# A change to a kernel

A Trainium2 kernel in raw Bass. Each change is traced through the code before it is run; then its result is given, and at the end why.

## The inputs

From the reference program:

~~~python
D_MODEL = 1024
BATCH = 1
SEQ = 512
DEPTH = 2
BRANCH_W = D_MODEL // 2
N_BRANCHES = 3
POOL_WINDOWS = (2, 4, 8, 16)
POOL_GROUPS = 4
POOL_GROUP_W = BRANCH_W // POOL_GROUPS
RET_HEADS = 4
RET_HEAD_DIM = BRANCH_W // RET_HEADS
RET_CHUNK = 128
ROPE_BASE = 10000.0
RWKV_HEAD_DIM = 64
RWKV_HEADS = BRANCH_W // RWKV_HEAD_DIM
RWKV_W_LORA = 64
RWKV_A_LORA = 64
RWKV_SHIFT_W = 3 * BRANCH_W + RWKV_W_LORA + RWKV_A_LORA
IN_SPLIT_SIZES = (BRANCH_W, BRANCH_W, BRANCH_W, BRANCH_W, BRANCH_W, BRANCH_W,
                  RWKV_SHIFT_W, BRANCH_W, N_BRANCHES * D_MODEL)
D_IN = sum(IN_SPLIT_SIZES)
NORM_EPS = 1e-6
RET_NORM_EPS = 1e-5
RWKV_NORM_EPS = 64e-5
DEPTH_2 = 1
HEAD_DIM = 64
N_HEADS_DIL = 8
N_HEADS_FOX = 8
D_DIL = N_HEADS_DIL * HEAD_DIM
D_FOX = N_HEADS_FOX * HEAD_DIM
D_MIX = D_DIL + D_FOX
D_IN_2 = 3 * D_DIL + 3 * D_FOX + N_HEADS_FOX
DILATED_BRANCHES = ((128, 1), (512, 4), (2048, 16))
SEG = 128
BLOCK_Q = 128
N_BUCKETS = 32
MAX_DISTANCE = 2048
def setup_inputs(seed=0):
    out = dict(first_inputs(seed))
    for name, value in second_inputs(seed + 1).items():
        if name != "x":
            out[name + "_2"] = value
    return out
def setup_inputs(seed=0):
    import zlib
    import numpy as np
    out = dict(_drawn_inputs(seed))
    spreads = {}
    factors = {'ret_norm_g': 3.015,
     'rwkv_w2': 4.266,
     'rwkv_a0': 3.454,
     'rwkv_ln_w': 3.297,
     'rwkv_ln_b': 8.0,
     'out_norm_dil_2': 3.667,
     'out_norm_fox_2': 2.961,
     'ffn_norm_2': 3.028,
     'b_router_group_2': 4.818,
     'b_router_expert_2': 8.0,
     'final_norm_2': 2.722}
    for name, (base, spread) in spreads.items():
        noise = np.random.default_rng([zlib.crc32(name.encode()), seed]).standard_normal(out[name].shape)
        drawn = base * np.exp(spread * noise) if base else spread * noise
        out[name] = __import__('jax').numpy.asarray(drawn.astype(out[name].dtype))
    for name, factor in factors.items():
        out[name] = (out[name] * factor).astype(out[name].dtype)
    return out
~~~

## The kernel

This version passes the check below. Parts that the changes do not touch are left out, as marked.

~~~python
import math
from contextlib import ExitStack
import numpy as np
import concourse.bass as bass
from concourse import mybir
F32 = mybir.dt.float32
FR = mybir.dt.float32r
I32 = mybir.dt.int32
ALU = mybir.AluOpType
ACT = mybir.ActivationFunctionType
AX_X = mybir.AxisListType.X
P = 128
T = 512
NT = T // P
D = 1024
KD = D // P
W = 512
CW = W // P
LAYERS = 2
RET_H, RET_D = 4, 128
RW_H, RW_D = 8, 64
WINDOWS = (2, 4, 8, 16)
RMS_EPS = 1e-6
RET_EPS = 1e-5
# ... lines 25 to 31 stand in the diff
NEG = -1e30
DIL_ROW = T + P
BUCKETS, MAX_DISTANCE = 32, 2048
DILATIONS, SEG = (1, 4, 16), 128
# ... lines 36 to 42 left out
CHUNK = KD * P
RING = 3
FIRST, LAYER_B = {}, 0
for _n, _w in [("r", CW), ("wl", 1), ("k", CW), ("lora", 1), ("v", CW), ("pu", CW), ("pg", CW), ("pool_w", 1),
               ("retq", CW), ("retk", CW), ("retv", CW), ("rg", CW), ("tg", CW), ("merge", KD // 2 * 9), ("wo", KD)]:
    FIRST[_n] = LAYER_B
# ... lines 49 to 55 left out
_names = [("pool_scale", 4), ("ret_norm_g", 4), ("mu", 13), ("w0", 4), ("a0", 4),
# ... lines 57 to 61 left out
_names = [("c", 8), ("norm_g", LAYERS * 8), ("b_ada", LAYERS * 24), ("final_g", 8), ("attn_norm", 8), ("out_norm", 8), ("ffn_norm", 8), ("w_f", KD * 8), ("w_route", KD * 36), ("b_route", 1),
          ("b_forget", 1), ("rel", 8)]
GCOL, NGLOB = {}, 0
# ... lines 65 to 71 stand in the diff
for _n, _w in _names:
    CCOL[_n] = (NCONST, NCONST + _w)
    NCONST += _w
def constants():
    i = np.arange(P)
    row, col = i[:, None], i[None, :]
    out = np.zeros((P, NCONST), np.float32)
    def put(name, a):
        out[:, CCOL[name][0]:CCOL[name][1]] = a
    put("ident", np.eye(P))
    put("blk64", row // RW_D == col // RW_D)
    put("mean", np.full((P, P), 1.0 / D))
    put("ones", np.ones((P, P)))
# ... lines 85 to 92 stand in the diff
                                    for g in log_gamma], 1))
    put("ret_q", np.concatenate([np.exp(g * (col + 1.0)) + 0 * row for g in log_gamma], 1))
    put("ret_k", np.stack([np.exp(g * (P - 1 - i)) * scale for g in log_gamma], 1))
    put("freq", (np.float32(10000.0) ** (-np.arange(64, dtype=np.float32) / np.float32(64)))[None, :])
# ... lines 97 to 104 left out
def distance_table():
# ... lines 106 to 111 left out
    count = sum(((dist >= 0) & (dist % r == 0) & (dist // r <= SEG)).astype(np.int32) for r in DILATIONS)
# ... lines 113 to 116 left out
def program(nc, ada, wstream, lparams, gparams, consts, distances, experts, last_norm, x_in, pos_in, out):
    with ExitStack() as ctx:
        one_pass = {}
        def sb(name, shape, dt=F32, split=False):
            tensor = ctx.enter_context(nc.sbuf_tensor(name, shape, dt))
            if split:
                one_pass[name] = nc.alloc_sbuf_tensor_at(name + "_r", shape, FR, offset=nc.sbuf_base - 4 * math.prod(shape[1:]))
            return tensor
        def r(a):
            return bass.AP(tensor=one_pass[a.tensor.name], offset=a.offset, ap=a.ap)
        SEM, PER, given = {}, {}, {}
# ... lines 128 to 131 left out
        def inc(ins, name, by=1):
            given[name] = given.get(name, 0) + by
            ins.then_inc(SEM[name], by)
        wmem = sb("wmem", [P, 2 * RING, CHUNK], split=True)
# ... lines 136 to 138 left out
        lpar = sb("lpar", [P, NPAR])
        gpar = sb("gpar", [P, NGLOB])
        cst = sb("cst", [P, NCONST])
        slots = sb("slots", [P, 9, CW, T], split=True)
# ... lines 143 to 150 stand in the diff
        mod = sb("mod", [P, 32])
        omm = sb("omm", [P, 13 + CW])
        e_end = sb("e_end", [P, CW, NT])
        c_act = sb("c_act", [P, KD])
        posi = sb("posi", [P, NT], I32)
        posf = sb("posf", [P, NT])
        cosT = sb("cosT", [P, NT, 64])
        sinT = sb("sinT", [P, NT, 64])
        hsum = sb("hsum", [P, 32])
        hvar = sb("hvar", [P, 32])
        slot_idx = sb("slot_idx", [P, TOP_K, NT], I32)
        tile_exp = sb("tile_exp", [P, EXTRA + 1], I32)
        dram = lambda name, shape: nc.dram_tensor(name, shape, F32).ap()
        dil_rows = dram("dil_rows", (DIL_H, P * DIL_ROW))
        x_slots = dram("x_slots", (TILES * SLOT, D))
        y_slots = dram("y_slots", (TILES * SLOT, D))
        banks = ctx.enter_context(nc.psum_tensor("banks", [P, 8, T], F32))
        def par(name, c=None):
# ... lines 169 to 173 left out
        def con(name, c=None):
            a, b = CCOL[name]
            return cst[:, a:b] if c is None else cst[:, a + c:a + c + 1]
        ident = con("ident")
        SL = [slots[:, i] for i in range(9)]
# ... lines 179 to 184 stand in the diff
        br_rwkv = X3
        rq_raw, rk_raw, rv_tok, ret_gate = X1, V_, KK, K_
# ... lines 187 to 200 left out
        def job(name, drained, k):
            jobs.append((name, drained, k))
# ... lines 203 to 216 left out
            job(f"pu{c}", "pu_ready", 1 + c)
        for c in range(CW):
# ... lines 219 to 224 stand in the diff
        for c in range(CW):
            job(f"py{c}", "pool_done", 1 + c)
        for n in range(NT):
            for h in range(RW_H):
# ... lines 229 to 241 stand in the diff
            if n < NT - 1:
                job(f"s{n}", "s_added", 1 + n)
# ... lines 244 to 277 left out
        JOB = {name: j for j, (name, _, _) in enumerate(jobs)}
        full_of = lambda name: ("bank_full", JOB[name] + 1)
        chunk_used = [full_of(f"r{c}") for c in range(CW)] + [full_of("wl")]
# ... lines 281 to 292 left out
        for s in range(RING):
            sem(f"wload{s}", 16 * LAYER_B // RING)
# ... lines 295 to 303 left out
        for name, per in (("bank_full", NJ), ("params_loaded", 16), ("x_done", 8), ("mod_ready", 1), ("omm_ready", 2), ("xsq_ready", 8), ("xsq_summed", 7),
                          ("rms_ready", 1), ("rms_sqrt", 1),
                          ("h_scaled", 8), ("h_ready", 8), ("mix_scaled", 13), ("mixed", 13), ("wl_tanh", 1),
                          ("g_ready", 4), ("a_ready", 4), ("kk_ready", 2), ("kss_ready", 4), ("kss_sqrt", 1),
                          ("k_mod", 2), ("rk_ready", 1), ("kk_unit", 2), ("bonus_ready", 4),
# ... lines 309 to 316 stand in the diff
                          ("ktail_ready", 1), ("pret_ready", 4), ("o_ready", 4), ("R_ready", 3), ("o_norm", 7),
                          ("o_sqrt", 1), ("ret_done", 4), ("gate_sig", 24), ("merged", 40),
                          ("w_high", LAYER_B - len(WHOLE)), ("w_split", LAYER_B - len(WHOLE)), ("half_used", 6), ("h_high", 8),
# ... lines 320 to 322 left out
        def landed(engine, b, base=0):
            engine.wait_ge(SEM[f"wload{b % RING}"], base + 16 * (b // RING + 1))
# ... lines 325 to 334 left out
        WEIGHED = 5
        ada_acc = [flat_ztp[:, i * 256:(i + 1) * 256] for i in range(3)]
        ada_prod = [[flat_ztp[:, (3 + 3 * i + j) * 256:(4 + 3 * i + j) * 256] for j in range(KD - WEIGHED)] for i in range(3)]
        with nc.Block() as block:
# ... lines 339 to 380 left out
                        mm = nc.tensor.matmul(banks[:, 1], con("mean"), hT[:, k, :], start=(k == 0), stop=(k == KD - 1))
# ... lines 382 to 384 left out
            def _(act):
# ... lines 386 to 389 left out
                for b in range(SETUP_B):
# ... lines 391 to 393 left out
                    for k in range(WEIGHED, KD):
                        ins = nc.scalar.activation(ada_prod[b % 3][k - WEIGHED], ada_ring[b % RING][:, k * 256:(k + 1) * 256],
                                                   ACT.Copy, scale=c_act[:, k:k + 1])
                    ins.then_inc(SEM["ada_prod"], 1)
# ... lines 398 to 402 left out
                    if 0 <= j < 2 * DIL_H:
                        act.wait_ge(SEM["dr_full"], j + 1)
                        nc.scalar.activation(dil_sb[j // 2][:, j % 2 * HALF_ROW:(j % 2 + 1) * HALF_ROW],
                                             banks[:, 4 + j % 4, 0:HALF_ROW], ACT.Copy).then_inc(SEM["dr_drained"], 1)
# ... lines 407 to 414 left out
                    if b == SETUP_B - 3:
                        act.wait_ge(SEM["first_sum"], 1)
                        nc.scalar.activation(rstd[:, :], banks[:, 1], ACT.Sqrt, bias=con("eps")).then_inc(SEM["first_root"], 1)
                act.wait_ge(SEM["dr_stored"], 16 * DIL_H)
            @block.vector
            def _(dve):
                v = nc.vector
                def rotary_angles():
# ... lines 423 to 425 left out
                    def rope(ins):
                        n_rope[0] += 1
                        ins.then_inc(SEM["rope_step"], 1)
# ... lines 429 to 446 left out
                for b in range(SETUP_B):
# ... lines 448 to 456 left out
                    for k in range(WEIGHED):
                        w_k, c_k = ada_ring[b % RING][:, k * 256:(k + 1) * 256], c_act[:, k:k + 1]
                        if k == 0:
                            ins = v.tensor_scalar(acc, w_k, c_k, None, ALU.mult)
                        else:
                            dve.wait_ge(SEM["ada_step"], (WEIGHED + 1) * b + k)
                            ins = v.scalar_tensor_tensor(acc, w_k, c_k, acc, ALU.mult, ALU.add)
                        ins.then_inc(SEM["ada_step"], 1)
# ... lines 465 to 475 left out
            def _(pool):
                for b in range(SETUP_B):
                    first, second, third = ada_prod[b % 3]
                    pool.wait_ge(SEM["ada_prod"], b + 1)
                    nc.gpsimd.tensor_tensor(first, first, second, ALU.add).then_inc(SEM["ada_pool"], 1)
                    pool.wait_ge(SEM["ada_pool"], 2 * b + 1)
                    nc.gpsimd.tensor_tensor(first, first, third, ALU.add).then_inc(SEM["ada_pool"], 1)
        with nc.Fori(0, LAYERS) as L:
# ... lines 484 to 494 stand in the diff
                def after(name, k=None):
                    pe.wait_ge(SEM[name], PER[name] if k is None else k)
                def open_bank(name):
                    j = state_["job"]
                    assert jobs[j][0] == name, (name, jobs[j])
                    if j >= 8:
                        after(*jobs[j - 8][1:])
                    state_["job"] = j + 1
                    return banks[:, j % 8]
                def full(mm):
                    inc(mm, "bank_full")
# ... lines 506 to 571 left out
                for c in range(CW):
                    o = open_bank(f"kss{c}")
                    full(nc.tensor.matmul(o, con("blk64"), X1[:, c, :], start=True, stop=True))
                project("pu")
                project("pg")
                after("rk_ready")
# ... lines 578 to 587 stand in the diff
                for n in range(NT):
                    transposes(f"tk{n}", [K_[:, c, n * P:n * P + P] for c in range(CW)])
                pool_w = whole(FIRST["pool_w"])
# ... lines 591 to 595 left out
                for n in range(NT):
                    t0 = n * P
                    for h in range(RW_H):
                        o = open_bank(f"gram{n}{h}")
                        p0, c = 64 * (h % 2), h // 2
                        for i, (lhs, rhs) in enumerate(((A_, KK), (A_, R_), (K_, KK), (K_, R_))):
                            mm = nc.tensor.matmul(o[:, i * P:i * P + P], lhs[p0:p0 + 64, c, t0:t0 + P],
# ... lines 603 to 616 stand in the diff
                                mm = nc.tensor.matmul(o[:, i * P:i * P + P], gm[:, u, 0, :], tt[:, u, :],
# ... lines 618 to 627 stand in the diff
                                    mm = nc.tensor.matmul(o[:, i * P:i * P + P], zt[:, u, :], pt[:, u, :],
                                                          start=True, stop=True)
                                full(mm)
                            o = open_bank(f"zn{n}{l}{g}")
# ... lines 632 to 650 left out
                    if n > 0:
                        for c in range(CW):
                            nc.tensor.matmul(o_y[:, c * P:c * P + P], R_[:, c, t0:t0 + P], state[:, c, :],
                                             start=(c == 0), stop=False, skip_group_check=True)
                    for h in range(RW_H):
                        cols = slice(h * 64, h * 64 + 64)
# ... lines 657 to 663 stand in the diff
                    full(mm)
                    if n < NT - 1:
                        o_s = open_bank(f"s{n}")
# ... lines 667 to 731 left out
                for cp in range(KD // 2):
                    first = FIRST["merge"] + 9 * cp
# ... lines 734 to 757 left out
                full(nc.tensor.matmul(o, con("mean"), hT[:, 0, :], start=True, stop=True))
                assert state_["job"] == NJ
            @block.scalar
            def _(act):
                def after(name, k=None):
                    act.wait_ge(SEM[name], PER[name] if k is None else k)
                def bank(name):
                    act.wait_ge(SEM["bank_full"], JOB[name] + 1)
                    return banks[:, JOB[name] % 8]
# ... lines 767 to 804 left out
                for c in range(CW):
                    inc(nc.scalar.activation(pool_u[:, c, :], bank(f"pu{c}"), ACT.Copy), "pu_ready")
                    high(FIRST["pu"] + c + RING)
                for c in range(CW):
                    inc(nc.scalar.activation(pool_gate[:, c, :], bank(f"pg{c}"), ACT.Silu), "pg_ready")
                    high(FIRST["pg"] + c + RING)
# ... lines 811 to 822 stand in the diff
                    inc(nc.scalar.activation(b_tok[:, n, :], bank(f"tb{n}"), ACT.Copy), "tok_ready")
                after("bonus_ready")
                for n in range(NT):
                    inc(nc.scalar.activation(k_tok[:, n, :], bank(f"tk{n}"), ACT.Copy), "tok_ready")
                for n in range(NT):
                    for g in range(2):
                        inc(nc.scalar.activation(tt[:, 4 * g:4 * g + 4, :].rearrange("p u t -> p (u t)"),
# ... lines 830 to 836 stand in the diff
                for z, what in ((rq_raw, "q"), (rk_raw, "k"), (rv_tok, "v")):
                    for b in range(2):
                        at = FIRST[f"ret{what}"] + 2 * b
# ... lines 840 to 865 left out
                for cp in range(KD // 2):
                    first = FIRST["merge"] + 9 * cp
# ... lines 868 to 894 left out
            def _(dve):
                v = nc.vector
                def after(name, k=None):
                    dve.wait_ge(SEM[name], PER[name] if k is None else k)
                def bank(name):
                    dve.wait_ge(SEM["bank_full"], JOB[name] + 1)
                    return banks[:, JOB[name] % 8]
                done = {}
                def step(ins, name):
                    inc(ins, name)
                    done[name] = done.get(name, 0) + 1
                    after(name, done[name])
# ... lines 907 to 951 left out
                for c in range(CW):
                    for n in range(NT):
                        t0 = n * P
                        last = v.tensor_tensor_scan(X2[:, c, t0:t0 + P], con("ones"), G_[:, c, t0:t0 + P], 0.0,
# ... lines 956 to 1003 stand in the diff
                        flat_state = state[:, :, :].rearrange("p c f -> p (c f)")
                        o = bank(f"s{n}")
# ... lines 1006 to 1010 left out
                            last = v.scalar_tensor_tensor(state[:, c, :], state[:, c, :], e_end[:, c, n:n + 1], con("blk64"),
                                                          ALU.mult, ALU.mult)
                        inc(last, "s_ready")
                        after("s_ready", n + 1)
                def head_norm(z, squares, heads, width, eps, name, sqrt_name):
                    z3 = z.rearrange("p n (h d) -> p (n h) d", d=width)
                    q3 = squares.rearrange("p n (h d) -> p (n h) d", d=width)
                    mean, var = hsum[:, 0:heads], hvar[:, 0:heads]
# ... lines 1019 to 1115 left out
            def _(pool):
                g = nc.gpsimd
                count = [0]
                def low(first, end):
                    for b in range(first, end):
                        if b not in WHOLE:
                            pool.wait_ge(SEM["w_high"], split_count(b))
                            hi, lo = chunk(b)
                            inc(g.tensor_tensor(r(lo), lo, r(hi), ALU.subtract), "w_split")
                def step(ins):
                    inc(ins, "pool_step")
                    count[0] += 1
                    pool.wait_ge(SEM["pool_step"], count[0])
                tmp = [zt.rearrange("p u t -> p (u t)")[:, i * T:i * T + T] for i in range(2)]
                fix = tt.rearrange("p u t -> p (u t)")[:, 0:16]
                low(0, FIRST["pg"])
                for i, w in enumerate(WINDOWS):
# ... lines 1133 to 1141 left out
                    step(g.tensor_tensor(fix, src[:, 0:16], con("inv_count")[:, 16 * i:16 * i + 16], ALU.mult))
                    step(g.tensor_tensor(fix, fix, u[:, 0:16], ALU.subtract))
                    step(g.tensor_scalar(src, src, 1.0 / w, None, ALU.mult))
                    step(g.tensor_tensor(u, src, u, ALU.subtract))
# ... lines 1146 to 1152 stand in the diff
          nc.all_engine_barrier()
        layer_ctx.close()
# ... lines 1155 to 1184 left out
        JOB = {name: j for j, (name, _, _) in enumerate(jobs)}
# ... lines 1186 to 1188 left out
        chunk_used = []
# ... lines 1190 to 1235 left out
        with nc.Block() as block:
            @block.sync
            def _(sp):
                def load_chunk(b):
                    name, count = chunk_used[b - RING]
                    sp.wait_ge(SEM[name], count)
                    sp.dma_start(wmem[:, b % RING], wstream[LAYERS * LAYER_B + b]).then_inc(SEM[f"wload{b % RING}"], 16)
                for b in range(RING, OUT + RING):
                    load_chunk(b)
                    if CW < b <= CW + DIL_H:
                        h = b - CW - 1
                        skew = dil_rows[h:h + 1, P - 1:P - 1 + P * (DIL_ROW - 1)].rearrange("a (p y) -> (a p) y", y=DIL_ROW - 1)
                        sp.dma_start(bias_d[h], skew[:, 0:T]).then_inc(SEM["bias_loaded"], 16)
                sp.wait_ge(SEM["zero_set"], 1)
                sp.dma_start(x_slots.rearrange("(i p) d -> p i d", p=SLOT),
                             zeros[0:SLOT].unsqueeze(1).broadcast_to([SLOT, TILES, D])).then_inc(SEM["x_zeroed"], 16)
                sp.dma_start(y_slots[EXPERTS * SLOT:TILES * SLOT].rearrange("(i p) d -> p i d", p=SLOT),
                             zeros[0:SLOT].unsqueeze(1).broadcast_to([SLOT, EXTRA, D])).then_inc(SEM["x_zeroed"], 16)
# ... lines 1254 to 1260 left out
            def _(pe):
                at = [0]
                def after(name, k):
                    pe.wait_ge(SEM[name], k)
                def open_bank(name):
                    j = at[0]
                    assert att_jobs[j][0] == name, (name, att_jobs[j])
                    if j >= RB:
                        after(*att_jobs[j - RB][1:])
                    at[0] = j + 1
                    return banks[:, j % RB]
                def full(mm):
                    mm.then_inc(SEM["att_full"], 1)
# ... lines 1274 to 1288 left out
                    mm = nc.tensor.matmul(o, con("mean"), squares_mem[:, k, :], start=(k == 0), stop=(k == KD - 1))
# ... lines 1290 to 1330 left out
                def scores(i):
                    kind, tb, h = heads[i]
                    q, k = ((qd, kd), (qf, kf))[kind]
                    p0, c, n = 64 * (h % 2), h // 2, (tb + 1) * P
# ... lines 1335 to 1406 left out
                nc.tensor.matmul(o[:, 0:NT * EXPERTS], con("gram")[:, 0:P], in_tile, start=True, stop=False, skip_group_check=True)
                full(nc.tensor.matmul(o[:, EXPERTS:(NT + 1) * EXPERTS], con("ones"), before, start=False, stop=True,
                                      skip_group_check=True))
# ... lines 1410 to 1412 left out
            def _(act):
                def after(name, k):
                    act.wait_ge(SEM[name], k)
                def bank(name):
                    act.wait_ge(SEM["att_full"], JOB[name] + 1)
                    return banks[:, JOB[name] % RB]
                def mean_root(i, name, k0):
# ... lines 1420 to 1424 left out
                    nc.scalar.activation(rstd[:, :], bank(f"ss{i}"), ACT.Sqrt, bias=con("eps")).then_inc(SEM["n_root"], 1)
                def high(b):
                    if b < ATT_B:
                        w = landed(act, b, 16 * LAYERS * LAYER_B // RING)
                        nc.scalar.activation(r(chunk(b)[0]), w, ACT.Copy).then_inc(SEM["a_high"], 1)
                nc.scalar.activation(r(w_f[:, 0]), glob("w_f"), ACT.Copy).then_inc(SEM["f_high"], 1)
# ... lines 1431 to 1434 left out
                for k in range(KD):
                    after("n_out", KD + k + 1)
                    nc.scalar.activation(r(h_hi[:, k, :]), hT[:, k, :], ACT.Copy).then_inc(SEM["hn_high"], 1)
                after("f_step", 2)
                nc.scalar.activation(f_tmp, f_tmp, ACT.Exp).then_inc(SEM["f_act"], 1)
                after("f_act", 1)
                nc.scalar.activation(f_tmp, f_tmp, ACT.Ln, bias=1.0).then_inc(SEM["f_act"], 1)
                for i, (z, what) in enumerate(((qd, "qd"), (kd, "kd"), (vd, "vd"), (qf, "qf"), (kf, "kf"), (vf, "vf"))):
                    for c in range(CW):
# ... lines 1444 to 1450 left out
                        nc.scalar.activation(dst, o, ACT.Copy).then_inc(SEM["qkv_ready"], 1)
                        if what[0] != "v" or c % 2 == 1:
                            high(CW * i + c + RING)
                for h in range(FOX_H):
                    nc.scalar.activation(neg_c[:, h, :], bank(f"nc{h}"), ACT.Copy).then_inc(SEM["nc_ready"], 1)
# ... lines 1456 to 1461 left out
                for i, (kind, tb, h) in enumerate(heads):
# ... lines 1463 to 1466 left out
                    if i >= 1:
# ... lines 1468 to 1471 left out
                        nc.scalar.activation(p_buf[j % 2][:, 0:m], bank(f"p{j}")[:, 0:m], ACT.Copy).then_inc(SEM["pt_ready"], 1)
# ... lines 1473 to 1476 left out
                nc.scalar.activation(p_buf[j % 2], bank(f"p{j}"), ACT.Copy).then_inc(SEM["pt_ready"], 1)
# ... lines 1478 to 1487 left out
                for c in range(KD):
                    o = bank(f"ot{c}")
                    nc.scalar.activation(r(h_hi[:, c, :]), o, ACT.Copy, scale=glob("out_norm", c))
                    nc.scalar.activation(oT[:, c, :], o, ACT.Copy, scale=glob("out_norm", c)).then_inc(SEM["oT_ready"], 1)
# ... lines 1492 to 1494 left out
                for name, rows, done in (("hk", h_rows, "h_tok"), ("xk", x_rows, "x_tok")):
# ... lines 1496 to 1499 left out
                    if name == "hk":
                        after("route_step", 5)
                        nc.scalar.activation(rt[:, 0, :, 0:4], rt[:, 0, :, 0:4], ACT.Exp).then_inc(SEM["route_exp"], 1)
                        after("route_step", 30)
                        nc.scalar.activation(rt[:, 4, :, 3:4], rt[:, 4, :, 2:3], ACT.Exp).then_inc(SEM["route_exp"], 1)
            @block.vector
            def _(dve):
                v = nc.vector
                count = {}
                def after(name, k):
                    dve.wait_ge(SEM[name], k)
                def bank(name):
                    dve.wait_ge(SEM["att_full"], JOB[name] + 1)
                    return banks[:, JOB[name] % RB]
                def step(ins, name):
                    ins.then_inc(SEM[name], 1)
                    count[name] = count.get(name, 0) + 1
                    after(name, count[name])
                def scale(out_, gain):
# ... lines 1519 to 1547 left out
                for n in range(NT):
                    first = 0.0 if n == 0 else f_sb[:, n * P - 1:n * P]
                    step(v.tensor_tensor_scan(f_sb[:, n * P:n * P + P], con("ones")[0:FOX_H, :], f_tmp[:, n * P:n * P + P],
                                              first, ALU.mult, ALU.add), "negc_step")
                after("bias_loaded", 16 * DIL_H)
                for i, (kind, tb, h) in enumerate(heads):
                    n = (tb + 1) * P
                    if kind:
                        after("nc_ready", h + 1)
                        bias = neg_c[:, h, 0:n]
                    else:
                        bias = bias_d[h][:, T - n:T]
# ... lines 1560 to 1585 left out
                col = lambda i, j: rt[:, i, :, j:j + 1]
# ... lines 1587 to 1626 left out
                for n in range(1, NT):
                    ins = v.tensor_tensor(where[:, n, :], where[:, n - 1, :], chosen[:, n, :], ALU.add)
                    if n < NT - 1:
                        route_op(ins)
                ins.then_inc(SEM["m_ready"], 1)
# ... lines 1632 to 1637 left out
                route_op(v.tensor_tensor_scan(incl, con("ones")[:, 0:EXPERTS], extra, 0.0, ALU.mult, ALU.add))
# ... lines 1639 to 1660 left out
            def _(pool):
                def low(first, end):
                    for b in range(first, end):
                        pool.wait_ge(SEM["a_high"], b + 1)
                        hi, lo = chunk(b)
                        nc.gpsimd.tensor_tensor(r(lo), lo, r(hi), ALU.subtract).then_inc(SEM["a_split"], 1)
# ... lines 1667 to 1669 left out
                pool.wait_ge(SEM["att_full"], JOB["vf3"] + 1)
# ... lines 1671 to 1680 left out
        rows = hT[:, :, :].rearrange("p k t -> p (k t)")
# ... lines 1682 to 1710 left out
        with nc.Block() as block:
            @block.sync
            def _(sp):
                def load_rows(b, tile):
                    sp.dma_start(xs[b], x_slots[bass.ds(tile * SLOT, SLOT)]).then_inc(SEM[f"xs_loaded{b}"], 16)
# ... lines 1716 to 1762 left out
            def _(act):
                def copy_turned(b, tile, early):
# ... lines 1765 to 1767 left out
                    nc.scalar.activation(xsT[b][:, 0:4 * SLOT], banks[:, 0, 0:4 * SLOT], ACT.Copy).then_inc(SEM["xs_act"], 1)
                def body(it, first, last):
                    for b in range(UNROLL):
# ... lines 1771 to 1780 left out
                        nc.scalar.activation(ys[b][:, halves[0]], banks[0:SLOT, 4 + (2 * b) % 4], ACT.Copy).then_inc(SEM["y_act"], 1)
# ... lines 1782 to 1806 left out
            def _(pool):
                with pool.Fori(0, ROUNDS) as it:
                    for b in range(UNROLL):
# ... lines 1810 to 1812 left out
                        pool.dma_start(y_slots[bass.ds(tile * SLOT, SLOT)], ys[b]).then_inc(SEM[f"ys_stored{b}"], 16)
# ... lines 1814 to 1824 left out
        with nc.Block() as block:
            @block.sync
            def _(sp):
                def body(i, first):
# ... lines 1829 to 1831 left out
                    sp.dma_start(xs[0], x_slots[bass.ds((i + EXPERTS) * SLOT, SLOT)]).then_inc(SEM["e_loaded"], 16)
                    sp.dma_start(gu_mem[0], experts[bass.ds(e, 1), :, 0:GU].rearrange("a p w -> (a p) w")).then_inc(SEM["e_loaded"], 16)
# ... lines 1834 to 1919 left out
def pack(i):
    f = lambda n: np.asarray(i[n])
    col = lambda a: a.reshape(-1, P).T
# ... lines 1923 to 1996 left out
~~~

## The check

Each version is built for the chip and then run in the instruction-level simulator with its race detector on. The run must end, and the outputs must be finite and agree with the reference within bounds. A version can fail by a data race, a semaphore race, a deadlock, NaN or inf, wrong values, a read of memory that it has not written, or a refusal by the build. The simulator fills memory that was never written with NaN and refuses most reads of bytes that still belong to an earlier tile. The race detector takes semaphore waits and drains, with what follows from them, as order. Queue order serves between TensorE's matmuls and transposes, except in the row-tile case below; on another engine it does not order a compute instruction's write after an earlier compute instruction's read, whatever the distance. It also counts as data races, when nothing orders them, two engines on one PSUM bank and 32-partition quadrant, reads included; two matmuls from different row tiles of one tiling mode into one bank and quadrant; and two Pool instructions in which different Q7 cores both read or both write the same 16 partitions, the cores being counted from each operand's start partition. A wait on an engine's compute instruction covers its earlier compute instructions. Most reads of SBUF or PSUM bytes last written under another tensor's name are refused, padding included.

## Change 1, to the kernel above

~~~diff
--- before.py
+++ after.py
@@ -25,7 +25,10 @@
 RW_EPS = 64e-5
 DECAY = -math.exp(-0.5)
 OFF = -DECAY * P / 2
-LEVELS = tuple(2 ** i for i in range(1, 7))
+SUB = 32
+SUBS = P // SUB
+LEVELS = (SUB, 2 * SUB)
+NL = len(LEVELS)
 FOX_H = DIL_H = 8
 HD = 64
 ATT_SCALE = HD ** -0.5
@@ -65,7 +68,7 @@
 for _n, _w in _names:
     GCOL[_n] = (NGLOB, NGLOB + _w)
     NGLOB += _w
-_names = [("ident", P), ("blk64", P), ("mean", P), ("ones", P), ("gram", W), ("lvl", 6 * P), ("lvl1", 2 * P),
+_names = [("ident", P), ("blk64", P), ("mean", P), ("ones", P), ("gram", W), ("lvl", NL * P),
           ("ret_mask", W), ("ret_q", W), ("ret_k", 4), ("freq", 64), ("inv_count", 64), ("off", 2), ("causal", P),
           ("iota", 64), ("rev", 8), ("eps", 1)]
 CCOL, NCONST = {}, 0
@@ -85,8 +88,6 @@
     strict, incl = row < col, row <= col
     put("gram", np.concatenate([strict, incl, strict, incl], 1))
     put("lvl", np.concatenate([((row // b) % 2 == 1) & (col // b == row // b - 1) for b in LEVELS], 1))
-    pair = (row % 2 == 0) & (col == row + 1)
-    put("lvl1", np.concatenate([pair, pair.T], 1))
     log_gamma = np.log1p(-(2.0 ** (-5.0 - np.arange(RET_H))))
     scale = RET_D ** -0.5
     put("ret_mask", np.concatenate([np.where(incl, np.exp(g * np.maximum(col - row, 0)), 0) * scale
@@ -143,8 +144,8 @@
         br_pool = sb("br_pool", [P, CW, T], split=True)
         gm_mem = sb("gm_mem", [P, 4096], split=True)
         ztp = sb("ztp", [P, 3, 8, P], split=True)
-        w_sb = sb("w_sb", [P, T])
-        u_sb = sb("u_sb", [P, T])
+        wu_sb = sb("wu_sb", [P, 2 * T])
+        w_sb, u_sb = wu_sb[:, 0:T], wu_sb[:, T:2 * T]
         state = sb("state", [P, CW, P], split=True)
         rstd = sb("rstd", [P, T])
         mods = sb("mods", [P, LAYERS, 32])
@@ -179,6 +180,12 @@
         R_, K_, X1, X2, X3, G_, V_, A_, KK = SL
         gm = gm_mem[:, :].rearrange("p (u k t) -> p u k t", u=8, k=4)
         zt, tt, pt = ztp[:, 0], ztp[:, 1], ztp[:, 2]
+        flat_x2 = X2.rearrange("p c t -> p (c t)")
+        dg_part = pt.rearrange("p u t -> p (u t)").rearrange("p (n h j) -> p n h j", n=NT, h=RW_H)
+        dg_rows = wu_sb[:, :].rearrange("p (i j) -> p i j", i=SUB)
+        inv_rows = flat_x2[:, 0:SUB * SUB].rearrange("p (i j) -> p i j", i=SUB)
+        inv_tmp = flat_x2[:, SUB * SUB:2 * SUB * SUB]
+        inv_part = flat_x2[:, SUB * SUB:2 * SUB * SUB].rearrange("p (n h j) -> p n h j", n=NT, h=RW_H)
         b_tok, v_tok, k_tok, y_tok = (s.rearrange("p n f -> p n f") for s in (X1, G_, V_, X2))
         pool_u = gm_mem[:, 0:2048].rearrange("p (c t) -> p c t", c=CW)
         pool_gate = gm_mem[:, 2048:4096].rearrange("p (c t) -> p c t", c=CW)
@@ -219,6 +226,9 @@
             job(f"pg{c}", "pg_ready", 1 + c)
         for c in range(CW):
             job(f"bs{c}", "bonus_ready", 1 + c)
+        for n in range(NT):
+            for g in range(2):
+                job(f"dg{n}{g}", "dg_ready", 1 + 2 * n + g)
         for i, what in enumerate("vbk"):
             for n in range(NT):
                 job(f"t{what}{n}", "tok_ready", 1 + NT * i + n)
@@ -229,13 +239,13 @@
                 job(f"gram{n}{h}", "gram_ready", 1 + 8 * n + h)
             for g in range(2):
                 job(f"ti{n}{g}", "tinit_ready", 1 + 2 * n + g)
-            for l in range(6):
+            for l in range(NL):
                 for g in range(2):
-                    job(f"p{n}{l}{g}", "p_ready", 1 + 12 * n + 2 * l + g)
+                    job(f"p{n}{l}{g}", "p_ready", 1 + 2 * NL * n + 2 * l + g)
                 for g in range(2):
-                    if l < 5:
-                        job(f"tn{n}{l}{g}", "t_ready", 1 + 10 * n + 2 * l + g)
-                    job(f"zn{n}{l}{g}", "z_ready", 3 + 14 * n + 2 * l + g)
+                    if l < NL - 1:
+                        job(f"tn{n}{l}{g}", "t_ready", 1 + 2 * (NL - 1) * n + 2 * l + g)
+                    job(f"zn{n}{l}{g}", "z_ready", 1 + 2 * NL * n + 2 * l + g)
             job(f"w{n}", "w_ready", 1 + n)
             job(f"u{n}", "u_ready", 1 + n)
             job(f"y{n}", "y_ready", 1 + n)
@@ -309,8 +319,10 @@
                           ("pu_ready", 4), ("pg_ready", 4), ("pool_step", 10 * 2 + 4 * 4), ("pool_d", 4),
                           ("pool_done", 4), ("g_sum", 1), ("g_prev", 1), ("exp_prev", 1), ("exp_plus", 1),
                           ("exp_minus", 1), ("ar_ready", 2), ("bk_ready", 2), ("tok_ready", 12),
-                          ("gram_ready", 32), ("z_masked", 8), ("tinit_ready", 8), ("p_ready", 48),
-                          ("t_ready", 40), ("z_ready", 56), ("w_ready", 4), ("u_ready", 4), ("y_ready", 4),
+                          ("dg_ready", 8), ("dg_gathered", 16 * NT * SUBS), ("inv_step", 2 * SUB), ("inv_ready", 1),
+                          ("inv_spread", 16 * NT * SUBS), ("z_clear", 4), ("z_init", NT * SUBS),
+                          ("gram_ready", 32), ("tinit_ready", 8), ("p_ready", 8 * NL),
+                          ("t_ready", 8 * (NL - 1)), ("z_ready", 8 * NL), ("w_ready", 4), ("u_ready", 4), ("y_ready", 4),
                           ("s_added", 3), ("s_ready", 3), ("y_norm", 7), ("y_sqrt", 1), ("y_scaled", 4),
                           ("rwkv_done", 4), ("rg_ready", 4), ("ret_tok", 12), ("retg_ready", 4),
                           ("rot_step", 6), ("rot_ready", 2), ("qT_ready", 4), ("qd_ready", 4), ("kT_ready", 4),
@@ -484,11 +496,24 @@
           with nc.Block() as block:
             @block.sync
             def _(sp):
-                for b in range(LAYER_B):
-                    name, count = chunk_used[b]
-                    sp.wait_ge(SEM[name], count)
-                    inc(sp.dma_start(wmem[:, b % RING], wstream[bass.ds(L * LAYER_B + (b + RING), 1)].rearrange("a p n -> (a p) n")),
-                        f"wload{b % RING}", 16)
+                def load_chunks(first, end):
+                    for b in range(first, end):
+                        name, count = chunk_used[b]
+                        sp.wait_ge(SEM[name], count)
+                        inc(sp.dma_start(wmem[:, b % RING], wstream[bass.ds(L * LAYER_B + (b + RING), 1)].rearrange("a p n -> (a p) n")),
+                            f"wload{b % RING}", 16)
+                sub_rows = lambda k: slice(k * SUB, k * SUB + SUB)
+                row_of = lambda n, k: slice((n * SUBS + k) * RW_H, (n * SUBS + k + 1) * RW_H)
+                load_chunks(0, FIRST["pool_w"])
+                for n in range(NT):
+                    sp.wait_ge(SEM["dg_ready"], 2 * n + 2)
+                    for k in range(SUBS):
+                        inc(sp.dma_start(dg_rows[row_of(n, k)].rearrange("h i j -> i h j"), dg_part[sub_rows(k), n]), "dg_gathered", 16)
+                sp.wait_ge(SEM["inv_ready"], 1)
+                for n in range(NT):
+                    for k in range(SUBS):
+                        inc(sp.dma_start(inv_part[sub_rows(k), n].rearrange("i h j -> h i j"), inv_rows[row_of(n, k)]), "inv_spread", 16)
+                load_chunks(FIRST["pool_w"], LAYER_B)
             @block.tensor
             def _(pe):
                 state_ = {"job": 0}
@@ -578,10 +603,19 @@
                 for c in range(CW):
                     o = open_bank(f"bs{c}")
                     full(nc.tensor.matmul(o, con("blk64"), X3[:, c, :], start=True, stop=True))
+                after("ar_ready", 1)
+                after("bk_ready", 1)
+                for n in range(NT):
+                    for g in range(2):
+                        o = open_bank(f"dg{n}{g}")
+                        for i in range(4):
+                            p0, c = 64 * (i % 2), 2 * g + i // 2
+                            mm = nc.tensor.matmul(o[:, i * P:i * P + P], A_[p0:p0 + 64, c, n * P:n * P + P],
+                                                  KK[p0:p0 + 64, c, n * P:n * P + P], start=True, stop=True)
+                        full(mm)
                 after("mixed")
                 for n in range(NT):
                     transposes(f"tv{n}", [V_[:, c, n * P:n * P + P] for c in range(CW)])
-                after("bk_ready", 1)
                 for n in range(NT):
                     transposes(f"tb{n}", [A_[:, c, n * P:n * P + P] for c in range(CW)])
                 after("bk_ready", 2)
@@ -603,14 +637,15 @@
                                                   rhs[p0:p0 + 64, c, t0:t0 + P], start=True, stop=True)
                         full(mm)
                     for g in range(2):
-                        after("z_ready", 14 * n + 1 + g)
+                        after("z_init", SUBS * (n + 1))
                         transposes(f"ti{n}{g}", [zt[:, u, :] for u in range(4 * g, 4 * g + 4)])
-                    for l in range(6):
+                    for l in range(NL):
                         for g in range(2):
                             if l == 0:
+                                after("gram_ready", 8 * n + 4 * g + 4)
                                 after("tinit_ready", 2 * n + 1 + g)
                             else:
-                                after("t_ready", 10 * n + 2 * (l - 1) + 1 + g)
+                                after("t_ready", 2 * (NL - 1) * n + 2 * (l - 1) + 1 + g)
                             o = open_bank(f"p{n}{l}{g}")
                             for i in range(4):
                                 u = 4 * g + i
@@ -618,10 +653,10 @@
                                                       start=True, stop=True)
                             full(mm)
                         for g in range(2):
-                            after("p_ready", 12 * n + 2 * l + 1 + g)
+                            after("p_ready", 2 * NL * n + 2 * l + 1 + g)
                             if l > 0:
-                                after("z_ready", 14 * n + 2 * l + 1 + g)
-                            if l < 5:
+                                after("z_ready", 2 * NL * n + 2 * (l - 1) + 1 + g)
+                            if l < NL - 1:
                                 o = open_bank(f"tn{n}{l}{g}")
                                 for i in range(4):
                                     u = 4 * g + i
@@ -657,7 +692,7 @@
                         nc.tensor.matmul(o_y[:, cols], gm[:, h, 3, :], v_tok[:, n, cols],
                                          start=(n == 0 and h == 0), stop=False, skip_group_check=True)
                     after("w_ready", n + 1)
-                    after("z_ready", 14 * n + 14)
+                    after("z_ready", 2 * NL * (n + 1))
                     for h in range(RW_H):
                         mm = nc.tensor.matmul(o_u[:, h * 64:h * 64 + 64], zt[:, h, :], w_sb[:, h * 64:h * 64 + 64],
                                               start=True, stop=True)
@@ -811,12 +846,19 @@
                     if c == 1:
                         after("g_sum")
                         nc.scalar.activation(e_end[:, :, :], X2[:, :, P - 1:T:P], ACT.Exp, scale=DECAY)
-                        inc(nc.scalar.activation(X1[:, :, :], X2[:, :, :], ACT.Exp, scale=DECAY, bias=con("off", 0)), "exp_plus")
+                        inc(nc.scalar.activation(X1[:, :, :], X2[:, :, :], ACT.Exp, scale=-DECAY, bias=con("off", 1)), "exp_minus")
                         after("g_prev")
                         inc(nc.scalar.activation(G_[:, :, :], G_[:, :, :], ACT.Exp, scale=DECAY, bias=con("off", 0)), "exp_prev")
-                        after("exp_plus")
-                        inc(nc.scalar.activation(X2[:, :, :], X2[:, :, :], ACT.Exp, scale=-DECAY, bias=con("off", 1)), "exp_minus")
-                after("ar_ready")
+                        after("exp_minus")
+                        inc(nc.scalar.activation(X2[:, :, :], X2[:, :, :], ACT.Exp, scale=DECAY, bias=con("off", 0)), "exp_plus")
+                for n in range(NT):
+                    for g in range(2):
+                        o = bank(f"dg{n}{g}").rearrange("p (h t) -> p h t", h=4)
+                        for k in range(SUBS):
+                            rows = slice(k * SUB, k * SUB + SUB)
+                            ins = nc.scalar.activation(dg_part[rows, n, 4 * g:4 * g + 4, :], o[rows, :, rows], ACT.Copy)
+                        inc(ins, "dg_ready")
+                after("bk_ready")
                 for n in range(NT):
                     inc(nc.scalar.activation(v_tok[:, n, :], bank(f"tv{n}"), ACT.Copy), "tok_ready")
                 for n in range(NT):
@@ -830,7 +872,7 @@
                                                  bank(f"ti{n}{g}"), ACT.Copy), "tinit_ready")
                     inc(nc.scalar.activation(w_sb[:, :], bank(f"w{n}"), ACT.Copy), "w_ready")
                     if n == 0:
-                        after("bk_ready")
+                        after("inv_spread")
                     inc(nc.scalar.activation(y_tok[:, n, :], bank(f"y{n}"), ACT.Copy), "y_ready")
                     if n == 0:
                         high(FIRST["pool_w"] + RING)
@@ -956,48 +998,58 @@
                                                     ALU.mult, ALU.add)
                 step(last, "g_sum")
                 inc(v.tensor_tensor(G_[:, :, :], X2[:, :, :], G_[:, :, :], ALU.subtract), "g_prev")
-                after("exp_plus")
-                inc(v.tensor_tensor(R_[:, :, :], R_[:, :, :], X1[:, :, :], ALU.mult), "ar_ready")
+                after("exp_minus")
+                inc(v.tensor_tensor(A_[:, :, :], A_[:, :, :], X1[:, :, :], ALU.mult), "bk_ready")
                 after("exp_prev")
                 inc(v.scalar_tensor_tensor(KK[:, :, :], KK[:, :, :], -1.0, G_[:, :, :], ALU.mult, ALU.mult), "ar_ready")
-                after("exp_minus")
-                inc(v.tensor_tensor(A_[:, :, :], A_[:, :, :], X2[:, :, :], ALU.mult), "bk_ready")
-                inc(v.tensor_tensor(K_[:, :, :], K_[:, :, :], X2[:, :, :], ALU.mult), "bk_ready")
+                inc(v.tensor_tensor(K_[:, :, :], K_[:, :, :], X1[:, :, :], ALU.mult), "bk_ready")
+                after("exp_plus")
+                inc(v.tensor_tensor(R_[:, :, :], R_[:, :, :], X2[:, :, :], ALU.mult), "ar_ready")
                 after("mixed")
                 for c in range(CW):
                     inc(v.tensor_tensor(X3[:, c, :], bank(f"bs{c}"), V_[:, c, :], ALU.mult), "bonus_ready")
+                after("ar_ready")
+                step(v.memset(flat_x2[:, 0:SUB * SUB], 0.0), "inv_step")
+                step(v.memset(flat_x2[:, 0:SUB * SUB:SUB + 1], 1.0), "inv_step")
+                after("dg_gathered")
+                for i in range(SUB - 1):
+                    rows, rest = i + 1, SUB - 1 - i
+                    tmp = inv_tmp[:, 0:rows * rest].rearrange("p (a j) -> p a j", a=rows)
+                    step(v.tensor_tensor(tmp, inv_rows[:, 0:rows, i:i + 1].broadcast_to([P, rows, rest]),
+                                         dg_rows[:, i:i + 1, i + 1:SUB].broadcast_to([P, rows, rest]), ALU.mult), "inv_step")
+                    ins = v.tensor_tensor(inv_rows[:, 0:rows, i + 1:SUB], inv_rows[:, 0:rows, i + 1:SUB], tmp, ALU.add)
+                    if i < SUB - 2:
+                        step(ins, "inv_step")
+                inc(ins, "inv_ready")
                 for c in range(CW):
                     o = bank(f"py{c}")
                     after("pg_ready", c + 1)
                     inc(v.scalar_tensor_tensor(br_pool[:, c, :], o, par("pool_scale", c), pool_gate[:, c, :],
                                                ALU.mult, ALU.mult), "pool_done")
                 flat = lambda a, g: a[:, 4 * g:4 * g + 4, :]
-                lvl1 = con("lvl1")
                 for n in range(NT):
                     for g in range(2):
                         for h in range(4 * g, 4 * g + 4):
                             inc(v.tensor_tensor(gm[:, h].rearrange("p k t -> p (k t)"), bank(f"gram{n}{h}"), con("gram"), ALU.mult),
                                 "gram_ready")
-                        after("gram_ready", 8 * n + 4 * g + 4)
-                        step(v.tensor_tensor(flat(zt, g), gm[:, 4 * g:4 * g + 4, 0, :],
-                                             lvl1[:, 0:P].unsqueeze(1).broadcast_to([P, 4, P]), ALU.mult), "z_masked")
-                        inc(v.tensor_tensor(flat(zt, g), flat(zt, g), ident.unsqueeze(1).broadcast_to([P, 4, P]), ALU.add),
-                            "z_ready")
-                    for l in range(6):
+                    for l in range(NL):
                         mask = con("lvl")[:, l * P:l * P + P].unsqueeze(1).broadcast_to([P, 4, P])
                         for g in range(2):
                             o = bank(f"p{n}{l}{g}").rearrange("p (u t) -> p u t", u=4)
                             inc(v.tensor_tensor(flat(pt, g), o, mask, ALU.mult), "p_ready")
                         for g in range(2):
-                            if l < 5:
+                            if l < NL - 1:
                                 o = bank(f"tn{n}{l}{g}").rearrange("p (u t) -> p u t", u=4)
                                 if l == 0:
                                     after("tinit_ready", 2 * n + 1 + g)
                                 else:
-                                    after("t_ready", 10 * n + 2 * (l - 1) + 1 + g)
+                                    after("t_ready", 2 * (NL - 1) * n + 2 * (l - 1) + 1 + g)
                                 inc(v.tensor_tensor(flat(tt, g), o, flat(tt, g), ALU.add), "t_ready")
                             o = bank(f"zn{n}{l}{g}").rearrange("p (u t) -> p u t", u=4)
-                            after("z_ready", 14 * n + 2 * l + 1 + g)
+                            if l == 0:
+                                after("z_init", SUBS * (n + 1))
+                            else:
+                                after("z_ready", 2 * NL * n + 2 * (l - 1) + 1 + g)
                             inc(v.tensor_tensor(flat(zt, g), o, flat(zt, g), ALU.add), "z_ready")
                     inc(v.tensor_copy(u_sb[:, :], bank(f"u{n}")), "u_ready")
                     if n < NT - 1:
@@ -1146,7 +1198,19 @@
                     inc(g.tensor_copy(u[:, 0:16], fix), "pool_d")
                     if i < 2:
                         low(FIRST["pg"] + 2 * i, FIRST["pg"] + 2 * i + 2)
-                low(FIRST["retq"], LAYER_B)
+                low(FIRST["retq"], FIRST["retq"] + 2)
+                pool.wait_ge(SEM["inv_spread"], 16 * NT * SUBS)
+                for n in range(NT):
+                    if n > 0:
+                        pool.wait_ge(SEM["bank_full"], JOB[f"u{n - 1}"] + 1)
+                    inc(g.memset(zt, 0.0), "z_clear")
+                    pool.wait_ge(SEM["z_clear"], n + 1)
+                    for k in range(SUBS):
+                        rows = slice(k * SUB, k * SUB + SUB)
+                        inc(g.tensor_copy(zt[rows, :, rows], inv_part[rows, n]), "z_init")
+                    if n == 0:
+                        low(FIRST["retq"] + 2, FIRST["retq"] + 3)
+                low(FIRST["retq"] + 3, LAYER_B)
           numbers = [SEM[name].num for name in LAYER_SEMS]
           assert numbers == list(range(numbers[0], numbers[-1] + 1))
           nc.sync.sem_clear(range(numbers[0], numbers[-1] + 1))
~~~

### Trace

1. The hunks in order.
 - Constants: SUB=32, SUBS=4, LEVELS=(32,64), NL=2; `lvl` shrinks and `lvl1` goes.
 - `w_sb` and `u_sb` become halves of `wu_sb`.
 - New views: `dg_part` over `pt`, `dg_rows` over `wu_sb`, and `inv_rows`, `inv_tmp`, `inv_part` over X2.
 - Eight `dg` jobs are added, and p/tn/zn are renumbered.
 - Semaphores: dg_ready, dg_gathered, inv_step, inv_ready, inv_spread, z_clear and z_init are added; exp roles move.
 - SP gains 16 gathers and 16 spreads.
 - PE gains `dg` matmuls; its z waits are renumbered.
 - ACT exchanges X1 and X2 in the exponentials and drains `dg`.
 - DVE reorders the products and adds a 31-step inversion.
 - Pool clears and fills `zt`.

2. Shapes. `pt` has 8*128=1024 elements, and `dg_part` needs 4*8*32=1024. `wu_sb` has 1024 = 32*32. The gathered rows are (4n+k)*8 to +8, so n=0,k=0 takes 0-7, n=2,k=1 takes 72-79, and n=3,k=3 takes 120-127. All 128 partitions are written before DVE's `after("dg_gathered")`, at 16*16=256. X2 columns 0-1023 are `inv_rows`, and 1024-2047 are `inv_tmp` and then `inv_part`. The largest tmp is 16*16=256 elements. The views fit.

3. Are the exponentials still ordered? ACT writes X1=exp_minus from X2, then exp_prev after `g_prev`, then overwrites X2 only after `exp_minus`. DVE finished reading X2 at g_prev. A_ takes bk_ready 1, KK ar_ready 1, K_ bk_ready 2, R_ ar_ready 2. ACT overwrites G_ and X1 after bk_ready 2, which covers the earlier KK read of G_. R_ is finished before bonus_ready, and bonus_ready precedes the tk drains, which gate the bank of gram00. These reads are ordered.

4. Inversion. Memsets wait for ar_ready 2, so R_'s read of X2 is over. For i=0 there are 1 row and 31 columns; for i=15, 16 and 16; for i=30, 31 and 1. Each product is waited for before the add, and each add but the last before the next product. The update inv[a,j] += inv[a,i]*N[i,j] uses only j>i, so an unmasked block is enough. Counts: 2 memsets + 31 products + 30 adds = 63, while `("inv_step", 2 * SUB)` says 64. No printed wait needs 64, since `step` waits on its own count. Whether a left-out line compares `given` with PER is not shown. This stays open as a possible build refusal.

5. Does `inv_part` survive `y_tok`? ACT waits for inv_spread before y0. y0 and y1 cover columns 0-1023. y2 covers `inv_part` for n=0,1, which Pool read before z_init 8. y3 covers n=2,3, read before z_init 16, which z_ready 16 and then y3 follow. This closes.

6. Pool. The n=0 memset of `zt` follows Pool's own waited steps. For n=1 it waits for bank_full of u0, whose matmuls follow z_ready 4. z_clear orders the memset before the copies at partitions 0, 32, 64 and 96, although their cores are counted from other starts. `low` of retq+2 waits for ACT's `high` after y0, and y0 needs only z_init 4. There is no cycle: SP loads chunks to b=pool_w-1 (retq+1 included), gathers, spreads, then goes on.

7. Renumbered levels. p_ready reaches 4*3+2+2=16, t_ready 2*3+2=8, z_ready 12+2+2=16. At l=0 `zn` waits z_init and the adds do too; at l=1 both wait 4n+1+g. The removed gram wait is replaced on PE by 8n+4g+4. These agree.

8. The SP access patterns. `dg_rows[...].rearrange("h i j -> i h j")` puts a free dimension first and the 8 partitions second; the spread's destination puts h first and the 32 partitions second. The Trainium skill's DMA page says that an SBUF-side pattern with a non-leading dimension stepping partitions mis-addresses, because the partition comes from dim 0 only, and that the compiler rejects the plain transposed form. Whether this three-dimensional form counts as that one is not settled by the printed lines. It is a fault in either case, as a refusal or as misplaced data.

9. The `dg` matmuls. One `o = open_bank(f"dg{n}{g}")` serves i=0..3 with `p0, c = 64 * (i % 2), 2 * g + i // 2`. For n=0,g=0:
 - i=0 reads partitions 0-63 and writes columns 0-127.
 - i=1 reads partitions 64-127 and writes columns 128-255 of the same bank.
 - i=2 and i=3 repeat this at columns 256 and 384.
 
 n=3,g=1 does the same with c=2,3. Do different columns save it? The Trainium skill's PSUM page says that two TensorE writes from different row tiles into one bank and quadrant collide, and that the clash is by bank and quadrant rather than by address. K=64 at starts 0 and 64 gives two row tiles of one mode, and both outputs cover all four quadrants.

10. Is there a wait between i=0 and i=1? The loop holds none; only the last matmul increments bank_full through `full(mm)`. TensorE queue order is excepted across row tiles by the check itself. The gram jobs differ: one head, hence one p0, fills each bank. The new loop therefore races on every schedule, first at dg00.

11. ACT's drain of dg00 waits for bank_full and writes `pt` in 32-partition blocks starting at 0, 32, 64 and 96, which are legal starts. The gather waits dg_ready 2n+2. This part is sound and does not touch the finding.

12. Ranking. The row-tile conflict in the `dg` banks is certain from printed lines and comes before the first gather. A build refusal could come earlier, from the partition-second DMA patterns or from the 63 against 64, but both hang on unshown behaviour. The forecast is a data race, with a build refusal as the main alternative.

Verdict before the run: it fails with a data race (chance of passing: 4 in 100).

### Result

The version was refused by the build.

~~~text
AssertionError: Cannot rearrange SBTensorHandle or PSumTensorHandle across different partitions
  line 2057, in kernel: program(nc, out=out, **args)
  line 497, in program: @block.sync
  line 511, in _: inc(sp.dma_start(dg_rows[row_of(n, k)].rearrange("h i j -> i h j"), dg_part[sub_rows(k), n]), "dg_gathered", 16)
~~~

## Trying a fix

Step 8 found it: line 511's `rearrange("h i j -> i h j")` moves `dg_rows`' partition dimension off dim 0; the spread has the same slip. DRAM scratch can carry both reorderings, with completion waits. Steps 4 and 9 are mended too: 63 counted steps, and one row tile per `dg` bank.

~~~diff
--- before.py
+++ after.py
@@ -166,4 +166,6 @@
         x_slots = dram("x_slots", (TILES * SLOT, D))
         y_slots = dram("y_slots", (TILES * SLOT, D))
+        dg_dram = dram("dg_dram", (P, SUB, SUB))
+        inv_dram = dram("inv_dram", (P, SUB, SUB))
         banks = ctx.enter_context(nc.psum_tensor("banks", [P, 8, T], F32))
         def par(name, c=None):
@@ -320,6 +322,6 @@
                           ("pool_done", 4), ("g_sum", 1), ("g_prev", 1), ("exp_prev", 1), ("exp_plus", 1),
                           ("exp_minus", 1), ("ar_ready", 2), ("bk_ready", 2), ("tok_ready", 12),
-                          ("dg_ready", 8), ("dg_gathered", 16 * NT * SUBS), ("inv_step", 2 * SUB), ("inv_ready", 1),
-                          ("inv_spread", 16 * NT * SUBS), ("z_clear", 4), ("z_init", NT * SUBS),
+                          ("dg_ready", 8), ("dg_gathered", 16 * (NT * SUBS + 1)), ("inv_step", 2 * SUB - 1), ("inv_ready", 1),
+                          ("inv_spread", 16 * (NT * SUBS + 1)), ("z_clear", 4), ("z_init", NT * SUBS),
                           ("gram_ready", 32), ("tinit_ready", 8), ("p_ready", 8 * NL),
                           ("t_ready", 8 * (NL - 1)), ("z_ready", 8 * NL), ("w_ready", 4), ("u_ready", 4), ("y_ready", 4),
@@ -509,9 +511,13 @@
                     sp.wait_ge(SEM["dg_ready"], 2 * n + 2)
                     for k in range(SUBS):
-                        inc(sp.dma_start(dg_rows[row_of(n, k)].rearrange("h i j -> i h j"), dg_part[sub_rows(k), n]), "dg_gathered", 16)
+                        inc(sp.dma_start(dg_dram[row_of(n, k)].rearrange("h i j -> i h j"), dg_part[sub_rows(k), n]), "dg_gathered", 16)
+                sp.wait_ge(SEM["dg_gathered"], 16 * NT * SUBS)
+                inc(sp.dma_start(dg_rows, dg_dram), "dg_gathered", 16)
                 sp.wait_ge(SEM["inv_ready"], 1)
+                inc(sp.dma_start(inv_dram, inv_rows), "inv_spread", 16)
+                sp.wait_ge(SEM["inv_spread"], 16)
                 for n in range(NT):
                     for k in range(SUBS):
-                        inc(sp.dma_start(inv_part[sub_rows(k), n].rearrange("i h j -> h i j"), inv_rows[row_of(n, k)]), "inv_spread", 16)
+                        inc(sp.dma_start(inv_part[sub_rows(k), n], inv_dram[row_of(n, k)].rearrange("h i j -> i h j")), "inv_spread", 16)
                 load_chunks(FIRST["pool_w"], LAYER_B)
             @block.tensor
@@ -610,5 +616,5 @@
                         o = open_bank(f"dg{n}{g}")
                         for i in range(4):
-                            p0, c = 64 * (i % 2), 2 * g + i // 2
+                            p0, c = 64 * g, i
                             mm = nc.tensor.matmul(o[:, i * P:i * P + P], A_[p0:p0 + 64, c, n * P:n * P + P],
                                                   KK[p0:p0 + 64, c, n * P:n * P + P], start=True, stop=True)
@@ -857,5 +863,5 @@
                         for k in range(SUBS):
                             rows = slice(k * SUB, k * SUB + SUB)
-                            ins = nc.scalar.activation(dg_part[rows, n, 4 * g:4 * g + 4, :], o[rows, :, rows], ACT.Copy)
+                            ins = nc.scalar.activation(dg_part[rows, n, g:RW_H:2, :], o[rows, :, rows], ACT.Copy)
                         inc(ins, "dg_ready")
                 after("bk_ready")
@@ -1200,5 +1206,5 @@
                         low(FIRST["pg"] + 2 * i, FIRST["pg"] + 2 * i + 2)
                 low(FIRST["retq"], FIRST["retq"] + 2)
-                pool.wait_ge(SEM["inv_spread"], 16 * NT * SUBS)
+                pool.wait_ge(SEM["inv_spread"], 16 * (NT * SUBS + 1))
                 for n in range(NT):
                     if n > 0:
~~~

Only DRAM views are now permuted, and SP waits for the 256 store increments, then for the inverse's 16, before reading back. Both totals become 272, and Pool's wait follows. Bank `dg{n}{g}` holds heads g, g+2, g+4, g+6, all at partition `64 * g`, and ACT drains them into those head places. The remaining risks are left-out users of `w_sb`, `u_sb` or X2, and wrong values from an unprinted dependence. A pass is more likely than not. Chance of passing: 72 in 100.

The patched version passed the check.

The run confirms that the patched version builds and passes; it was not run on a chip. The patch cures the fault and keeps the 32-row inversion. It gives up the direct copies: nothing enters `dg_rows` until all 16 stores have landed, and the inverse takes an extra trip through DRAM. The count of 63 and the regrouped `dg` banks were not tested alone, so the run proves neither necessary; the regrouping is called for by the check's own rule on row tiles.

## Why change 1 failed

The rule is the builder's own, as the message puts it for raw handles: a view of an `SBTensorHandle` or `PSumTensorHandle` may not be rearranged so that its partitions leave dim 0. The Trainium skill's DMA page gives the reason, since the partition is taken from dim 0 only. Before the change the six levels built the inverse on the engines, and no printed DMA exchanged partition and free axes on an SBUF side. The assertion falls on the first gather, so nothing later was judged.

On a chip. The build refuses this version, so no program exists and nothing reaches a chip.

The trace in hindsight. Step 8 found the place and the rule, then left it open: "Whether this three-dimensional form counts as that one is not settled by the printed lines." The quoted pattern string shows the partition axis leaving dim 0, and step 8 itself called that a fault in either case. Step 12 set the row-tile conflict first because it "comes before the first gather", but that is the order of a run, and the gather's view is made while the kernel is built. A build refusal precedes every race, so step 12 should have ranked it first; it kept the refusal only as the main alternative, as hanging "on unshown behaviour".

Step 9's row-tile conflict was not run here. The patched version gives each half its own bank with `p0, c = 64 * g, i`, so it does not have it. The rule that step 9 applies stands in the check, but it could decide the result only for a version that builds.

Step 4's 63 against 64 also stayed open. The patched version writes `2 * SUB - 1`, which agrees with the count of 63 and passes; no run shows whether 64 would have been refused.

To carry over. When a change adds a DMA that moves data between partitions and free positions, check on each SBUF side that the partition axis stays first in the rearranged view; if it does not, expect the builder to refuse it before any race can be seen. The message is about the rearranged view and not about the DMA, so check any other rearranged SBUF or PSUM view in the same way.
